# A change to a kernel

A Trainium2 kernel in raw Bass. Each change is traced through the code before it is run; then its result is given, and at the end why.

## The inputs

From the reference program:

~~~python
D_MODEL = 1024
BATCH = 1
SEQ = 512
DEPTH = 1
SG_WIDTH = 512
SG_GROUPS = 8
SG_GROUP_DIM = SG_WIDTH // SG_GROUPS
CHUNK = 128
CV_WIDTH = 512
CV_KERNEL = 31
SB_HEADS = 8
SB_HEAD_DIM = 64
SB_WIDTH = SB_HEADS * SB_HEAD_DIM
Q_BLOCK = 128
N_BRANCH = 3
D_FF = 2816
FFN_KERNEL = 3
IN_COLS = 2 * SG_WIDTH + 2 * CV_WIDTH + 3 * SB_WIDTH + N_BRANCH * D_MODEL
EPS = 1e-6
D_RNN = 1024
N_RNN_BLOCKS = 8
RNN_BLOCK = D_RNN // N_RNN_BLOCKS
CONV_WIDTH = 4
LRU_C = 8.0
HEAD_DIM = 64
N_Q_HEADS = 16
N_KV_HEADS = 4
Q_PER_KV = N_Q_HEADS // N_KV_HEADS
D_ATTN = N_Q_HEADS * HEAD_DIM
D_KV = N_KV_HEADS * HEAD_DIM
WINDOW = 128
BLOCK = 128
ROPE_DIM = HEAD_DIM // 4
ROPE_THETA = 500000.0
NORM_EPS = 1e-6
OFF_RNN_X = 0
OFF_RNN_G = OFF_RNN_X + D_RNN
OFF_Q = OFF_RNN_G + D_RNN
OFF_K = OFF_Q + D_ATTN
OFF_V = OFF_K + D_KV
OFF_ATTN_G = OFF_V + D_KV
OFF_MERGE_R = OFF_ATTN_G + D_ATTN
OFF_MERGE_A = OFF_MERGE_R + D_MODEL
D_IN = OFF_MERGE_A + D_MODEL
_drawn_inputs = setup_inputs
def setup_inputs(seed=0):
    out = dict(first_inputs(seed))
    for name, value in second_inputs(seed + 1).items():
        if name != "x":
            out[name + "_2"] = value
    return out
def setup_inputs(seed=0):
    import zlib
    import numpy as np
    out = dict(_drawn_inputs(seed))
    spreads = {}
    factors = {'sg_ln_g': 4.952,
     'sg_ln_b': 4.713,
     'cv_ln_g': 2.93,
     'cv_ln_b': 3.515,
     'q_norm_g': 7.554,
     'k_norm_g': 7.9,
     'norm_g_2': 8.0,
     'conv_b_2': 5.558,
     'lru_b_a_2': 42.343,
     'lru_b_x_2': 35.286,
     'attn_sinks_2': 38.72,
     'final_norm_g_2': 8.086}
    for name, (base, spread) in spreads.items():
        noise = np.random.default_rng([zlib.crc32(name.encode()), seed]).standard_normal(out[name].shape)
        drawn = base * np.exp(spread * noise) if base else spread * noise
        out[name] = __import__('jax').numpy.asarray(drawn.astype(out[name].dtype))
    for name, factor in factors.items():
        out[name] = (out[name] * factor).astype(out[name].dtype)
    return out
~~~

## The kernel

This version passes the check below. Parts that the changes do not touch are left out, as marked.

~~~python
import math
from contextlib import ExitStack
import concourse.bass as bass
from concourse import mybir
F32 = mybir.dt.float32
F32R = mybir.dt.float32r
ALU = mybir.AluOpType
ACT = mybir.ActivationFunctionType
AX = mybir.AxisListType
P = 128
SEQ = 512
TT = SEQ // P
D = 1024
KD = D // P
W = 512
KW = W // P
CHUNK = 128
CVK = 31
HEADS = 8
DH = 64
D_FF = 2816
NF = D_FF // P
FFK = 3
EPS = 1e-6
BIG = 1e30
RNN_TAPS = 4
KVH = 4
QPK = 4
ROPE_DIM = 16
ROPE_HALF = ROPE_DIM // 2
ROPE_THETA = 500000.0
LRU_C = 8.0
IN_U, IN_VSG, IN_P, IN_G, IN_Q, IN_K, IN_V, IN_GATE = (i * W for i in range(8))
IN2_U, IN2_G, IN2_Q, IN2_KV, IN2_GA, IN2_MR, IN2_MA = 0, 1024, 2048, 3072, 3584, 4608, 5632
U_A = 0
U_B = U_A + 16
U_C = U_B + 12
U_D = U_C + 36
U_E = U_D + 8
U_F = U_E + 2 * NF
U_G = U_F + NF
U_GA = U_G + 12
U_GR = U_GA + 8
U_H = U_GR + 16
U_O = U_H + 32
U_END = U_O + 8
BRANCHES = (0, 2, 1)
DR_A = KD
DR_B = DR_A + 16
DR_C = DR_B + 12
DR_D = DR_C + 48
DR_E = DR_D + KD
DR_F = DR_E + 2 * NF
DR_G = DR_F + KD
DR_GA = DR_G + 12
DR_GR = DR_GA + 8
DR_H = DR_GR + 16
DR_O = DR_H + 32
V_CVW = 0
V_QKG = V_CVW + CVK * KW
V_FW = [128, 128 + NF * 2, 256]
V_CW2 = V_FW[1] + NF * 2
V_LN1 = V_CW2 + RNN_TAPS * KD
V_FB = V_FW[2] + NF * 2
V_BG = V_FB + NF * 2
V_LN2 = V_BG + 3 * KD
V_NG2 = V_LN2 + KD
V_CVB = 384
V_CLG = V_CVB + KW
V_CLB = V_CLG + KW
V_CB2 = V_CLB + KW
V_BA = V_CB2 + KD
V_BX = V_BA + KD
V_LAM = V_BX + KD
V_END = V_LAM + KD
assert V_LN1 + KD == 256 and V_NG2 + KD == 384
S_RTOK = 0
S_SP8 = 4
S_QKS = 16
S_LN = 80
S_ATT = 140
S_FIN = 200
S_NSP8 = 220
N_VEC = 21
def unit_kind(n):
    if n < U_B or U_G <= n < U_GA or n >= U_O:
        return "T"
    if U_C <= n < U_D:
        return "M" if (n - U_C) % 6 < 4 else "T"
    if U_F <= n < U_G:
        return "F"
    return "M"
def program(nc, x, ln1_g, w_in, b_gate, sg_ln_g, sg_ln_b, sg_w, sg_b, w_a_out, cv_w, cv_b, cv_ln_g,
# ... lines 94 to 98 left out
    def at(name, shape, dt, kb):
        size = 4 * math.prod(shape[1:])
        assert base + int(kb * 1024) + size <= 229344, name
        return nc.alloc_sbuf_tensor_at(name, shape, dt, offset=base + int(kb * 1024))
    with ExitStack() as ctx:
        STAGE = at("STAGE", [P, 2, 2048], F32, 0)
        WH = at("WH", [P, 4, 1024], F32R, 16)
        WL = at("WL", [P, 4, 1024], F32R, 32)
        XH = at("XH", [P, KD, SEQ], F32R, 48)
        XL = at("XL", [P, KD, SEQ], F32R, 64)
        IDENT = at("IDENT", [P, P], F32, 80)
        NTRI = at("NTRI", [P, P], F32, 80.5)
        NONE_ = at("NONES", [P, P], F32, 81)
        ONES = at("ONES", [P, P], F32, 81.5)
        MSTR = at("MSTR", [P, 2, P], F32, 82)
        MMIN = at("MMIN", [P, 2, P], F32, 83)
        VEC = at("VEC", [P, 512], F32, 84)
        RBC = at("RBC", [P, SEQ], F32, 86)
        SGB = at("SGB", [P, KW, P], F32, 88)
        SMALL = at("SMALL", [P, 256], F32, 90)
        SS = at("SS", [P, SEQ], F32, 91)
        SQ = at("SQ", [P, SEQ], F32, 93)
        MINC = at("MINC", [P, P], F32, 95)
        SINK = at("SINK", [P, 16], F32, 95.5)
        ROPE = at("ROPE", [P, TT, 16], F32, 95.5625)
        XTOK = at("XTOK", [P, TT, D], F32, 96)
        QK = at("QK", [P, 2, TT, W], F32, 96)
        MERG = at("MERG", [P, KD, SEQ], F32, 96)
        XCM = at("XCM", [P, KD, SEQ], F32, 112)
        QKT = at("QKT", [P, 2, KW, SEQ], F32, 112)
        VATT = at("VATT", [P, TT, W], F32, 128)
        VSG = at("VSG", [P, TT, W], F32, 136)
        TG1 = at("TG1", [P, SEQ], F32, 144)
        CPAD = at("CPAD", [P, KW, 544], F32, 146)
        CACC = at("CACC", [P, KW, SEQ], F32, 155)
        UU = at("UU", [P, KW, SEQ], F32, 163)
        ATT = at("ATT", [P, KW, SEQ], F32, 171)
        SGLN = at("SGLN", [P, 2, W], F32, 171)
        ABUF = at("ABUF", [P, 1280], F32, 179)
        WT = at("WT", [P, 8, P], F32, 184)
        SGW = at("SGW", [P, 8, P], F32, 188)
        BH = at("BH", [P, KW, SEQ], F32R, 179)
        BL = at("BL", [P, KW, SEQ], F32R, 187)
        ROWS = at("ROWS", [P, 4, P], F32, 195)
        E1 = at("E1", [P, 1280], F32, 195)
        SPB = at("SPB", [P, 1280], F32, 200)
        TG0 = at("TG0", [P, SEQ], F32, 205)
        GS = at("GS", [P, 4, SEQ], F32, 195)
        TMPY = at("TMPY", [P, SEQ], F32, 203)
        X1 = at("X1", [P, KD, SEQ], F32, 112)
        MH = at("MH", [P, KD, SEQ], F32R, 128)
        ML = at("ML", [P, KD, SEQ], F32R, 144)
        GF = at("GF", [P, NF, SEQ], F32, 128)
        FH = at("FH", [P, 2, 2, SEQ], F32R, 172)
        FL = at("FL", [P, 2, 2, SEQ], F32R, 180)
        UPB = at("UPB", [P, 4, 516], F32, 188)
        YB = at("YB", [P, 4, SEQ], F32, 197)
        YA = at("YA", [P, KD, SEQ], F32, 96)
        Q2 = at("Q2", [P, TT, D], F32, 128)
        YR = at("YR", [P, KD, SEQ], F32, 128)
        KDUP = at("KDUP", [P, TT, KVH, 2 * DH], F32, 144)
        LRUW = at("LRUW", [P, 2 * KD, P], F32, 144)
# ... lines 161 to 163 left out
        AM = at("AM", [P, 3, P], F32, 182)
        S2 = [at("S2A", [P, 2, 2, 256], F32, 183.5), None]
        PT = at("PT", [P, 2, 2, 2, P], F32, 187.5)
        UP2 = at("UP2", [P, 2, 516], F32, 191.5)
        RT = at("RT", [P, 4, SEQ], F32, 196)
        S2[1] = at("S2B", [P, 2, 2, 256], F32, 195.625)
        RR = [at(f"RR{i}", [P, SEQ], F32, 199.625 + 2 * i) for i in range(2)]
        II = [at(f"II{i}", [P, SEQ], F32, 203.625 + 2 * i) for i in range(2)]
        UC = [at("UC0", [P, SEQ], F32, 80.5), at("UC1", [P, SEQ], F32, 88)]
        GT = at("GT", [P, 2, SEQ], F32, 91)
# ... lines 174 to 177 left out
        FG = at("FG", [P, D], F32, 148)
        TMP2 = at("TMP2", [P, SEQ], F32, 152)
        M2H = at("M2H", [P, KD, SEQ], F32R, 96)
        M2L = at("M2L", [P, KD, SEQ], F32R, 188)
        XT2 = at("XT2", [P, TT, D], F32, 48)
        SQF = at("SQF", [P, D], F32, 64)
        PS = ctx.enter_context(nc.psum_tensor("PS", [P, 8, 512], F32))
        XSCR = nc.dram_tensor("x_channel_major", [P, KD * SEQ], F32, kind="Internal").ap()
        def sem(name):
            return ctx.enter_context(nc.semaphore(name))
        landed = [sem("landed0"), sem("landed1")]
        x_in = [sem(f"x_in{t}") for t in range(TT)]
        vec_in, bc_in, sgw_in = sem("vec_in"), sem("bc_in"), sem("sgw_in")
        xscr_out, xres_in = sem("xscr_out"), sem("xres_in")
        lruw_in, fg_in, stored = sem("lruw_in"), sem("fg_in"), sem("stored")
        consts = sem("consts")
        ss_added = sem("ss_added")
        ss_clear = sem("ss_clear")
        hi_done, lo_done = sem("hi_done"), sem("lo_done")
        unit_done = sem("unit_done")
        drained = sem("drained")
        xt_done = sem("xt_done")
        vec_t, vec_ready = sem("vec_t"), sem("vec_ready")
        wt_t, wt_ready = sem("wt_t"), sem("wt_ready")
        xh_ready, xl_ready, sq_ready = sem("xh_ready"), sem("xl_ready"), sem("sq_ready")
        stat_done, ms_ready, rt_ready, r_ready = (sem("stat_done"), sem("ms_ready"),
                                                  sem("rt_ready"), sem("r_ready"))
        qk_sq, qk_red, qk_ms, qk_rt, qk_ready = (sem("qk_sq"), sem("qk_red"), sem("qk_ms"),
                                                 sem("qk_rt"), sem("qk_ready"))
        qkt_t, qkt_ready = sem("qkt_t"), sem("qkt_ready")
        vg_ready, vg_var, vg_sd, vn_ready = (sem("vg_ready"), sem("vg_var"), sem("vg_sd"),
                                             sem("vn_ready"))
        sg_done, sg_read = sem("sg_done"), sem("sg_read")
        sc_done, ln_ready, sp_ready, tri_done = (sem("sc_done"), sem("ln_ready"), sem("sp_ready"),
                                                 sem("tri_done"))
        min_ready, a_ready, av_done, att_read = (sem("min_ready"), sem("a_ready"), sem("av_done"),
                                                 sem("att_read"))
        tg_act, tg_used = sem("tg_act"), sem("tg_used")
        c_sum, c_mean, c_cent, c_sq, c_ssum, c_var, c_ve, c_sd, c_norm, c_ready = (
            sem("c_sum"), sem("c_mean"), sem("c_cent"), sem("c_sq"), sem("c_ssum"), sem("c_var"),
            sem("c_ve"), sem("c_sd"), sem("c_norm"), sem("c_ready"))
        bh_ready, bl_ready = sem("bh_ready"), sem("bl_ready")
        gs_ready, merged = sem("gs_ready"), sem("merged")
        mh_ready, ml_ready = sem("mh_ready"), sem("ml_ready")
        y_first, y_silu, gf_ready = sem("y_first"), sem("y_silu"), sem("gf_ready")
        y_conv = sem("y_conv")
        fh_ready, fl_ready = sem("fh_ready"), sem("fl_ready")
        rope_ready, rt_t, q2t_ready = sem("rope_ready"), sem("rt_t"), sem("q2t_ready")
        ya_silu = sem("ya_silu")
        uc_first, uc_ready, bd_done = sem("uc_first"), sem("uc_ready"), sem("bd_done")
        gate_ri, tanh_ready, a_exp = sem("gate_ri"), sem("tanh_ready"), sem("a_exp")
        bsq_ready, bsqrt, iu_ready, h_ready = (sem("bsq_ready"), sem("bsqrt"), sem("iu_ready"),
                                               sem("h_ready"))
        yr_ready, yg_sig, yg_ready = sem("yr_ready"), sem("yg_sig"), sem("yg_ready")
        s2_mask, qk2_done, s2_max, s2_exp, s2_ready, pt_t, pt_ready, pv_done, pv_read = (
            sem("s2_mask"), sem("qk2_done"), sem("s2_max"), sem("s2_exp"), sem("s2_ready"),
            sem("pt_t"), sem("pt_ready"), sem("pv_done"), sem("pv_read"))
        c_tap, y_tap = sem("c_tap"), sem("y_tap")
        bh2_ready, bl2_ready, gs2_ready, merged2 = (sem("bh2_ready"), sem("bl2_ready"),
                                                    sem("gs2_ready"), sem("merged2"))
        m2h_ready, m2l_ready = sem("m2h_ready"), sem("m2l_ready")
        x2t_t, x2t_ready, fin_sq, fin_ms, fin_sd, fin_ready = (
            sem("x2t_t"), sem("x2t_ready"), sem("fin_sq"), sem("fin_ms"), sem("fin_sd"),
            sem("fin_ready"))
        vchain, schain, gchain = sem("vchain"), sem("schain"), sem("gchain")
        def staged(n):
            kind, st, u = unit_kind(n), STAGE[:, n // 2 % 2, :], n % 2
            if kind == "M":
                return st.rearrange("p (k c) -> p k c", k=8)[:, :, u * P:(u + 1) * P]
            if kind == "T":
                return st[:, u * 1024:(u + 1) * 1024].rearrange("p (k c) -> p k c", k=2)
            return st.rearrange("p (k c) -> p k c", k=2)[:, :, u * 512:(u + 1) * 512]
        def ring(buf, n):
            k = 8 if unit_kind(n) == "M" else 2
            return buf[:, n % 4, :].rearrange("p (k c) -> p k c", k=k)
        def col(c, n=1):
            return VEC[:, c:c + n]
        def rows(w, r0, nr, c0, ncol):
            return w[0, r0 * P:(r0 + nr) * P, c0:c0 + ncol].rearrange("(k p) c -> p k c", p=P)
        def transfers():
            for c0 in (IN_Q, IN_K, IN_VSG, IN_V):
                for r0 in (0, 4):
                    yield rows(w_in, r0, 4, c0, 512)
            for c0 in (IN_P, IN_G, IN_P + 256, IN_G + 256, IN_U, IN_U + 256):
                yield rows(w_in, 0, 8, c0, 256)
            for b in BRANCHES:
                for quad in range(2):
                    for h in range(2):
                        yield rows(w_in, 0, 8, IN_GATE + b * D + quad * 512 + h * 256, 256)
                    yield rows((w_a_out, w_b_out, w_c_out)[b], 0, 4, quad * 512, 512)
            for m in range(4):
                yield rows(w_out, 0, 8, m * 256, 256)
            for f in range(NF // 2):
                yield rows(w_up, 0, 8, f * 256, 256)
                yield rows(w_up, 0, 8, D_FF + f * 256, 256)
            for kk in range(NF // 2):
                yield rows(w_down, 2 * kk, 2, 0, 1024)
            for c0 in (IN2_Q, IN2_Q + 512, IN2_KV):
                for r0 in (0, 4):
                    yield rows(w_in_2, r0, 4, c0, 512)
# ... lines 278 to 322 left out
        @block.gpsimd
        def _(pool):
            n = 0
            def mask(t, fill, in_value, pattern, base, mult, op):
                nonlocal n
                pool.memset(t, in_value).then_inc(gchain, 1)
                n += 1
                pool.wait_ge(gchain, n)
                pool.affine_select(out=t, in_=t, compare_op=op, fill=fill, base=base,
                                   pattern=pattern, channel_multiplier=mult).then_inc(consts, 1)
            mask(IDENT[:], 0.0, 1.0, [[-1, P]], 0, 1, ALU.is_equal)
            pool.memset(ONES[:], 1.0).then_inc(consts, 1)
            pool.memset(SS[:], 0.0).then_inc(ss_clear, 1)
            mask(MINC[:], 0.0, 1.0, [[1, P]], 0, -1, ALU.is_ge)
            mask(NTRI[:], 0.0, -1.0, [[-1, P]], 0, 1, ALU.is_ge)
            pool.memset(NONE_[:], -1.0).then_inc(consts, 1)
            mask(MSTR[:], 0.0, 1.0, [[0, 2], [1, P]], 0, -1, ALU.is_gt)
            mask(MMIN[:], -BIG, BIG, [[0, 2], [1, P]], 0, -1, ALU.is_gt)
            pool.memset(CPAD[:, :, 0:32], 0.0).then_inc(consts, 1)
            def squares(e):
                for k in range(KD):
                    pool.wait_ge(sq_ready, KD * e + k + 1)
                    if k == 0:
                        pool.wait_ge(ss_clear, e + 1)
                    else:
                        pool.wait_ge(ss_added, KD * e + k)
                    pool.tensor_tensor(SS[:], SS[:], SQ[:], ALU.add).then_inc(ss_added, 1)
                if e < 2:
                    pool.wait_ge(stat_done, e + 1)
                    pool.memset(SS[:], 0.0).then_inc(ss_clear, 1)
            squares(0)
            squares(1)
            pool.wait_ge(merged, KD)
            pool.memset(UPB[:, :, 0:4], 0.0).then_inc(consts, 1)
            squares(2)
            pool.wait_ge(unit_done, U_G)
            pool.memset(AM[:, 0, :], -BIG).then_inc(gchain, 1)
            pool.memset(AM[:, 1:3, :], 0.0).then_inc(gchain, 1)
            n += 2
            pool.wait_ge(gchain, n)
            pool.affine_select(out=AM[:, 1, :], in_=AM[:, 1, :], compare_op=ALU.is_gt, fill=-BIG,
                               base=0, pattern=[[1, P]], channel_multiplier=-1).then_inc(consts, 1)
            pool.affine_select(out=AM[:, 2, :], in_=AM[:, 2, :], compare_op=ALU.is_ge, fill=-BIG,
                               base=0, pattern=[[-1, P]], channel_multiplier=1).then_inc(consts, 1)
            pool.memset(K2T[:, :, 0:P], 0.0).then_inc(consts, 1)
            pool.memset(UP2[:, :, 0:4], 0.0).then_inc(consts, 1)
            for m in range(KD // 2):
                pool.wait_ge(yg_sig, 2 * m + 2)
                pool.tensor_tensor(GT[:], GT[:], UP2[:, :, 4:516], ALU.mult).then_inc(yg_ready, 1)
                pool.wait_ge(yg_ready, m + 1)
                for c in (2 * m, 2 * m + 1):
                    pool.wait_ge(h_ready, c + 1)
                    pool.tensor_tensor(YR[:, c, :], YR[:, c, :], GT[:, c % 2, :], ALU.mult)\
                        .then_inc(yr_ready, 1)
        @block.scalar
        def _(act):
            def vec_rows(c, src):
                n, r = src.shape[0], c
                assert r // P == (r + n - 1) // P
                act.dma_start(ROWS[r % P:r % P + n, r // P, :], src).then_inc(vec_in, 16)
            def r128(v):
                return v.rearrange("(n p) -> n p", p=P)
            def dma_vectors():
                vec_rows(V_LN1, r128(ln1_g[0]))
                for j in range(2):
                    vec_rows(V_FW[j], r128(ffn_conv_w[0, j]))
                vec_rows(V_CW2, conv_w_2[0].rearrange("j (n p) -> (j n) p", p=P))
                vec_rows(V_CVW, cv_w[0].rearrange("j (n p) -> (j n) p", p=P))
                for i, g in enumerate((q_norm_g, k_norm_g)):
                    for h in range(2):
                        act.dma_start(ROWS[V_QKG + i:V_QKG + i + 1, 0, h * DH:(h + 1) * DH], g)\
                           .then_inc(vec_in, 16)
                vec_rows(V_FW[2], r128(ffn_conv_w[0, 2]))
                vec_rows(V_FB, r128(ffn_conv_b[0]))
                vec_rows(V_BG, b_gate[0].rearrange("j (n p) -> (j n) p", p=P))
                vec_rows(V_LN2, r128(ln2_g[0]))
                vec_rows(V_NG2, r128(norm_g_2[0]))
                for c, v in ((V_CVB, cv_b), (V_CLG, cv_ln_g), (V_CLB, cv_ln_b), (V_CB2, conv_b_2),
                             (V_BA, lru_b_a_2), (V_BX, lru_b_x_2), (V_LAM, lru_lambda_2)):
                    vec_rows(c, r128(v[0]))
                return 21
            act.wait_ge(vec_ready, 1)
            assert dma_vectors() == N_VEC
            act.dma_start(SGW[:], sg_w[0].rearrange("g t s -> t g s")).then_inc(sgw_in, 16)
            act.dma_start(SGLN[:, 0, :], sg_ln_g[0].partition_broadcast(P)).then_inc(bc_in, 16)
            act.dma_start(SGLN[:, 1, :], sg_ln_b[0].partition_broadcast(P)).then_inc(bc_in, 16)
            for g in range(8):
                act.dma_start(SGB[g % 2 * DH:(g % 2 + 1) * DH, g // 2, :],
                              sg_b[0, g].partition_broadcast(DH)).then_inc(bc_in, 16)
            act.dma_start(SINK[:], attn_sinks_2[0].partition_broadcast(P)).then_inc(bc_in, 16)
            act.dma_start(ROPE[:], rope.rearrange("(t p) c -> p t c", p=P)).then_inc(bc_in, 16)
            ns = 0
            def link(ins):
                nonlocal ns
                ins.then_inc(schain, 1)
                ns += 1
                act.wait_ge(schain, ns)
            def hi(n, i=0):
                act.wait_ge(landed[n // 2 % 2], 16 * (n // 4 + 1) + 16 * i)
                if n >= 4:
                    act.wait_ge(unit_done, n - 3 + 4 * i)
                act.activation(ring(WH, n), staged(n), ACT.Copy).then_inc(hi_done, 1)
            def feed(e, k, src, g, dr):
                act.wait_ge(drained, dr)
                act.activation(XH[:, k, :], src[:, k, :], ACT.Copy, scale=col(g + k))\
                   .then_inc(xh_ready, 1)
                if KD * e + k > 0:
                    act.wait_ge(ss_added, KD * e + k)
                act.activation(SQ[:], src[:, k, :], ACT.Square).then_inc(sq_ready, 1)
            def roots(e):
                act.wait_ge(ms_ready, 2 * e + 1)
                act.activation(RBC[:], RBC[:], ACT.Sqrt).then_inc(rt_ready, 1)
                act.wait_ge(ms_ready, 2 * e + 2)
                act.activation(SMALL[:, 0:TT], SMALL[:, 0:TT], ACT.Sqrt).then_inc(rt_ready, 1)
# ... lines 437 to 463 left out
            for i in range(12):
# ... lines 465 to 482 left out
                if 0 <= h < HEADS:
                    b0 = 2 + 3 * (h % 2)
                    act.wait_ge(sc_done, h + 1)
                    if h > 0:
                        act.wait_ge(sp_ready, 3 * h)
                    link(act.activation(E1[:], PS[:, b0:b0 + 3, :].rearrange("p b c -> p (b c)")[:, 0:1280],
                                        ACT.Abs))
                    link(act.activation(E1[:], E1[:], ACT.Exp, scale=-1.0))
                    act.activation(E1[:], E1[:], ACT.Ln, bias=1.0).then_inc(ln_ready, 1)
                if i in (2, 3, 6, 7, 8, 9, 10, 11):
# ... lines 493 to 568 left out
            def ff_hi(kk):
                if kk >= 2:
                    act.wait_ge(unit_done, U_F + 2 * kk - 2)
                act.wait_ge(gf_ready, 2 * kk + 2)
                act.activation(FH[:, kk % 2], GF[:, 2 * kk:2 * kk + 2, :], ACT.Copy)\
                   .then_inc(fh_ready, 1)
# ... lines 575 to 583 left out
            lam = SMALL[:, S_SP8:S_SP8 + KD]
            link(act.activation(lam, col(V_LAM, KD), ACT.Exp, scale=-1.0))
            link(act.activation(lam, lam, ACT.Ln, bias=1.0))
            act.activation(SMALL[:, S_NSP8:S_NSP8 + KD], lam, ACT.Copy, scale=-LRU_C)
            link(act.activation(lam, lam, ACT.Copy, scale=LRU_C))
            for i in range(12):
                hi(U_G + i + 4)
            for m in range(KD):
# ... lines 592 to 599 left out
                act.activation(YA[:, m, :], YA[:, m, :], ACT.Silu).then_inc(ya_silu, 1)
            def window_exp(s):
                buf = S2[s % 2]
                act.wait_ge(s2_max, s + 1)
                for par in range(2):
                    for idx in range(2):
                        j = 2 * par + idx
                        act.activation(buf[:, par, idx, :], buf[:, par, idx, :], ACT.Exp,
                                       bias=SMALL[:, S_ATT + 4 + j:S_ATT + 5 + j],
                                       accum_out=SMALL[:, S_ATT + 12 + j:S_ATT + 13 + j])\
                           .then_inc(s2_exp, 1)
                act.activation(SMALL[:, S_ATT + 8:S_ATT + 12], SMALL[:, S_ATT + 8:S_ATT + 12],
                               ACT.Exp).then_inc(s2_exp, 1)
            def window_pt(s):
                act.wait_ge(pt_t, s + 1)
                if s > 0:
                    act.wait_ge(pv_done, s)
                act.activation(PT[:].rearrange("p a b c d -> p (a b c d)"),
                               PS[:, 4:6, :].rearrange("p b c -> p (b c)"), ACT.Copy)\
                   .then_inc(pt_ready, 1)
            def first_tap(c):
                act.wait_ge(drained, DR_GR + 4 * (c // 2) + c % 2 + 1)
                if c >= 2:
                    act.wait_ge(iu_ready, c - 1)
                    act.wait_ge(bsq_ready, c - 1)
                act.activation(UC[c % 2][:], UP2[:, c % 2, 4:516], ACT.Identity,
                               scale=col(V_CW2 + 3 * KD + c), bias=col(V_CB2 + c))\
                   .then_inc(uc_first, 1)
            def rec_sigmoid(c):
                act.wait_ge(bd_done, c + 1)
                if c >= 2:
                    act.wait_ge(h_ready, c - 1)
                act.activation(RR[c % 2][:], PS[:, 2, :], ACT.Sigmoid, bias=col(V_BA + c))\
                   .then_inc(gate_ri, 1)
                act.activation(II[c % 2][:], PS[:, 3, :], ACT.Sigmoid, bias=col(V_BX + c))\
                   .then_inc(gate_ri, 1)
            def rec_exp(c):
                act.wait_ge(gate_ri, 2 * c + 2)
                act.activation(YR[:, c, :], RR[c % 2][:], ACT.Exp,
                               scale=SMALL[:, S_NSP8 + c:S_NSP8 + c + 1]).then_inc(a_exp, 1)
                act.activation(RR[c % 2][:], RR[c % 2][:], ACT.Tanh,
                               scale=SMALL[:, S_SP8 + c:S_SP8 + c + 1]).then_inc(tanh_ready, 1)
            def rec_root(c):
                act.wait_ge(bsq_ready, c + 1)
                act.activation(RR[c % 2][:], RR[c % 2][:], ACT.Sqrt).then_inc(bsqrt, 1)
            act.wait_ge(consts, 13)
            for s in range(16 + 3):
                m, q = divmod(s, 4)
                if s < 16:
                    hi(U_GR + s + 4)
                if 2 <= s < 18:
                    window_pt(s - 2)
                if q in (1, 2) and s < 16:
                    first_tap(2 * m + q - 1)
                if q == 0 and m:
                    rec_sigmoid(2 * m - 1)
                    rec_exp(2 * m - 2)
                    rec_exp(2 * m - 1)
                if s < 16:
                    window_exp(s)
                if q == 1 and m:
                    rec_root(2 * m - 2)
                    rec_root(2 * m - 1)
                if q == 3 and s < 16:
                    rec_sigmoid(2 * m)
                    for c in (2 * m, 2 * m + 1):
                        act.wait_ge(drained, DR_GR + 4 * m + 2 + c % 2 + 1)
                        if c % 2 == 0:
                            act.wait_ge(uc_ready, 2 * m + 2)
                        act.activation(UP2[:, c % 2, 4:516], GT[:, c % 2, :], ACT.Sigmoid)\
                           .then_inc(yg_sig, 1)
            for i in range(8):
                if i == 0:
                    act.wait_ge(qk2_done, 16)
                    for k in range(KD):
                        act.wait_ge(yr_ready, k + 1)
                        act.activation(BH2[:, k, :], YR[:, k, :], ACT.Copy).then_inc(bh2_ready, 1)
                if i == 4:
                    act.wait_ge(unit_done, U_H + 16)
                    act.wait_ge(pv_read, 16)
                    for k in range(KD):
                        act.activation(BH2[:, k, :], YA[:, k, :], ACT.Copy).then_inc(bh2_ready, 1)
                for r in range(4):
                    hi(U_H + 4 * i + r + 4)
                    if r < 2:
                        act.wait_ge(drained, DR_H + 4 * i + r + 1)
                        act.activation(GS2[:, r, :], GS2[:, r, :], ACT.Sigmoid).then_inc(gs2_ready, 1)
                if i >= 4:
                    for m in (2 * i - 8, 2 * i - 7):
                        act.wait_ge(merged2, m + 1)
                        act.activation(M2H[:, m, :], MERG2[:, m, :], ACT.Copy).then_inc(m2h_ready, 1)
            for t in range(TT):
                act.wait_ge(x2t_t, t + 1)
                act.activation(XT2[:, t, :], PS[:, 4 + 2 * (t % 2):6 + 2 * (t % 2), :]
                               .rearrange("p b c -> p (b c)"), ACT.Copy).then_inc(x2t_ready, 1)
            for i in range(4):
                hi(U_O + i + 4)
            for t in range(TT):
                act.wait_ge(drained, DR_O + 4 + t + 1)
                if t:
                    act.wait_ge(fin_sq, t)
                act.activation(SQF[:], XT2[:, t, :], ACT.Square,
                               accum_out=SMALL[:, S_FIN + t:S_FIN + t + 1]).then_inc(fin_sq, 1)
            for t in range(TT):
                act.wait_ge(fin_ms, t + 1)
                act.activation(SMALL[:, S_FIN + t:S_FIN + t + 1], SMALL[:, S_FIN + t:S_FIN + t + 1],
                               ACT.Sqrt).then_inc(fin_sd, 1)
        @block.vector
        def _(dve):
            nv = 0
            def link(ins):
                nonlocal nv
                ins.then_inc(vchain, 1)
                nv += 1
                dve.wait_ge(vchain, nv)
            def lo(n, i=0):
                dve.wait_ge(hi_done, n + 1 + 4 * i)
                dve.tensor_tensor(ring(WL, n), staged(n), ring(WH, n).bitcast(F32), ALU.subtract)\
                   .then_inc(lo_done, 1)
            def feed(e, k, src, g):
                dve.wait_ge(xh_ready, KD * e + k + 1)
                dve.scalar_tensor_tensor(XL[:, k, :], src[:, k, :], col(g + k),
                                         XH[:, k, :].bitcast(F32), ALU.mult, ALU.subtract)\
                   .then_inc(xl_ready, 1)
            def norm(e):
                dve.wait_ge(stat_done, e + 1)
                dve.tensor_scalar(RBC[:], PS[:, 7, :], 1.0 / D, EPS, ALU.mult, ALU.add)\
                   .then_inc(ms_ready, 1)
                dve.tensor_scalar(SMALL[:, 0:TT], PS[:, 6, 0:TT], 1.0 / D, EPS, ALU.mult, ALU.add)\
                   .then_inc(ms_ready, 1)
                dve.wait_ge(rt_ready, 2 * e + 2)
                dve.reciprocal(SMALL[:, 0:TT], SMALL[:, 0:TT]).then_inc(r_ready, 1)
                dve.reciprocal(RBC[:], RBC[:]).then_inc(r_ready, 1)
            def rtok(t):
                return SMALL[:, t:t + 1]
# ... lines 735 to 751 left out
            for n in range(U_A, U_B + 4):
# ... lines 753 to 769 left out
                if n == U_B - 3:
                    dve.wait_ge(qk_rt, 1)
                    link(dve.reciprocal(ssq, ssq))
                    for i in range(2):
                        for tt in range(TT):
# ... lines 775 to 796 left out
            sd = SMALL[:, S_LN + 40:S_LN + 44]
            link(dve.reciprocal(sd, sd))
            for tt in range(TT):
                link(dve.tensor_scalar(VSG[:, tt, :], VSG[:, tt, :],
                                       SMALL[:, S_LN + 24 + 2 * tt:S_LN + 25 + 2 * tt],
                                       SMALL[:, S_LN + 40 + tt:S_LN + 41 + tt],
                                       ALU.subtract, ALU.mult))
                link(dve.tensor_tensor(VSG[:, tt, :], VSG[:, tt, :], SGLN[:, 0, :], ALU.mult))
                dve.tensor_tensor(VSG[:, tt, :], VSG[:, tt, :], SGLN[:, 1, :], ALU.add)\
                   .then_inc(vn_ready, 1)
# ... lines 807 to 827 left out
            def tg_mult(i):
                if i in tg_jobs:
                    k = tg_order.index(i)
                    dve.wait_ge(tg_act, k + 1)
                    dve.tensor_tensor(tg_jobs[i], tg_jobs[i], (TG0, TG1)[i % 2][:], ALU.mult)\
                       .then_inc(tg_used, 1)
# ... lines 834 to 892 left out
            for b in range(3):
                for q in range(2):
                    for r in range(6):
# ... lines 896 to 901 left out
                        if r == 5:
                            for m in range(4):
# ... lines 904 to 910 left out
                                if b:
# ... lines 912 to 916 left out
                                    else:
                                        link(ins)
                        if b < 2 and q == 0 and r == 0:
                            src = (UU, ATT)[b]
# ... lines 921 to 925 left out
                        if b == 1 and q == 1 and r == 5:
                            assert taps_done == CVK * KW
                            dve.wait_ge(c_tap, CVK * KW)
                            link(dve.tensor_tensor(TG1[:], CACC[:, 0, :], CACC[:, 1, :], ALU.add))
                            link(dve.tensor_tensor(TG0[:], CACC[:, 2, :], CACC[:, 3, :], ALU.add))
                            dve.tensor_tensor(TG1[:], TG1[:], TG0[:], ALU.add).then_inc(c_sum, 1)
                        if b == 2 and q == 0 and r == 0:
# ... lines 933 to 946 left out
                        if b == 2 and q == 0 and r == 2:
# ... lines 948 to 950 left out
                            dve.wait_ge(c_sd, 1)
                            link(dve.reciprocal(TG0[:], TG0[:]))
                            for c in range(KW):
                                dve.tensor_tensor(CACC[:, c, :], CACC[:, c, :], TG0[:], ALU.mult)\
# ... lines 955 to 974 left out
            def up_conv(r, f0, i):
                c = r % 2 + (NF if r >= 2 else 0) + 2 * f0 + 2 * i
                dve.wait_ge(y_first, 4 * f0 + r + 1 + 4 * i)
                dve.scalar_tensor_tensor(YB[:, r, :], UPB[:, r, 3:515], VEC[:, bass.ds(V_FW[1] + c, 1)],
                                         YB[:, r, :], ALU.mult, ALU.add).then_inc(y_tap, 1)
                dve.wait_ge(y_tap, 4 * f0 + r + 1 + 4 * i)
                dve.scalar_tensor_tensor(YB[:, r, :], UPB[:, r, 2:514], VEC[:, bass.ds(V_FW[0] + c, 1)],
                                         YB[:, r, :], ALU.mult, ALU.add).then_inc(y_conv, 1)
# ... lines 983 to 1005 left out
            def ff_lo(kk):
                dve.wait_ge(fh_ready, kk + 1)
                dve.tensor_tensor(FL[:, kk % 2], GF[:, 2 * kk:2 * kk + 2, :], FH[:, kk % 2].bitcast(F32),
                                  ALU.subtract).then_inc(fl_ready, 1)
# ... lines 1010 to 1043 left out
            for v, nh in ((Q2[:].rearrange("p t (h d) -> p t h d", d=DH), 16),
# ... lines 1045 to 1054 left out
                dve.tensor_tensor(r_[2], b2, cos, ALU.mult)
                link(dve.tensor_tensor(r_[3], a, sin, ALU.mult))
                dve.tensor_tensor(a, r_[0], r_[1], ALU.subtract).then_inc(rope_ready, 1)
                dve.tensor_tensor(b2, r_[2], r_[3], ALU.add).then_inc(rope_ready, 1)
            dve.wait_ge(rope_ready, 4)
            dve.tensor_copy(KDUP[:, :, :, DH:], KDUP[:, :, :, 0:DH]).then_inc(rope_ready, 1)
            for m in range(KD):
                dve.wait_ge(unit_done, U_GA + m + 1)
                dve.tensor_tensor(YA[:, m, :], PS[:, m % 2, :], RBC[:], ALU.mult).then_inc(drained, 1)
                lo(U_GA + m + 4)
            def window_read(s):
                g, nb = divmod(s, TT)
                dve.wait_ge(pv_done, s + 1)
                ya = YA[:, 2 * g:2 * g + 2, nb * P:(nb + 1) * P]
                dve.tensor_tensor(ya, PS[:, 6, 0:256].rearrange("p (i q) -> p i q", q=P), ya, ALU.mult)\
                   .then_inc(pv_read, 1)
            def att(c, n=4):
                return SMALL[:, S_ATT + c:S_ATT + c + n]
            def window_max(s):
                g, nb = divmod(s, TT)
                buf = S2[s % 2]
                dve.wait_ge(qk2_done, s + 1)
                if s >= 2:
                    dve.wait_ge(pt_t, s - 1)
                mask = AM[:, 1:3, :] if nb else AM[:, 0:3:2, :]
                for par in range(2):
                    dve.tensor_tensor(buf[:, par].rearrange("p i (b c) -> p i b c", b=2),
                                      PS[:, 6 + par, :].rearrange("p (i b c) -> p i b c", i=2, b=2),
                                      mask.unsqueeze(1).broadcast_to([P, 2, 2, P]),
                                      ALU.add).then_inc(s2_mask, 1)
                dve.wait_ge(s2_mask, 2 * s + 2)
                link(dve.tensor_reduce(att(0).rearrange("p (a b) -> p a b", a=2), buf[:], AX.X, ALU.max))
                sink = SINK[:, 4 * g:4 * g + 4].rearrange("p (i a) -> p a i", a=2)
                m2 = att(0).rearrange("p (a b) -> p a b", a=2)
                link(dve.tensor_tensor(m2, m2, sink, ALU.max))
                dve.tensor_scalar(att(4), att(0), -1.0, None, ALU.mult)
                dve.tensor_tensor(att(8).rearrange("p (a b) -> p a b", a=2), sink, m2, ALU.subtract)\
                   .then_inc(s2_max, 1)
            def window_norm(s):
                dve.wait_ge(s2_exp, 5 * s + 5)
                link(dve.tensor_tensor(att(16), att(12), att(8), ALU.add))
                link(dve.reciprocal(att(16), att(16)))
                v = S2[s % 2][:].rearrange("p a b c -> p (a b) c")
                dve.tensor_tensor(v, v, att(16).unsqueeze(2).broadcast_to([P, 4, 256]), ALU.mult)\
                   .then_inc(s2_ready, 1)
            def rec_conv(c):
                dve.wait_ge(uc_first, c + 1)
                for j in (2, 1, 0):
                    ins = dve.scalar_tensor_tensor(
                        UC[c % 2][:], UP2[:, c % 2, 1 + j:1 + j + SEQ], col(V_CW2 + KD * j + c),
                        UC[c % 2][:], ALU.mult, ALU.add)
                    if j:
                        link(ins)
                    else:
                        ins.then_inc(uc_ready, 1)
            def rec_input(c):
                dve.wait_ge(gate_ri, 2 * c + 2)
                dve.tensor_tensor(II[c % 2][:], II[c % 2][:], UC[c % 2][:], ALU.mult)\
                   .then_inc(iu_ready, 1)
            def rec_square(c):
                dve.wait_ge(a_exp, c + 1)
                dve.wait_ge(tanh_ready, c + 1)
                dve.wait_ge(iu_ready, c + 1)
                link(dve.tensor_tensor(UC[c % 2][:], YR[:, c, :], YR[:, c, :], ALU.mult))
                dve.scalar_tensor_tensor(RR[c % 2][:], UC[c % 2][:], 1.0, RR[c % 2][:], ALU.add,
                                         ALU.mult).then_inc(bsq_ready, 1)
            def rec_scan(c):
                dve.wait_ge(bsqrt, c + 1)
                link(dve.tensor_tensor(RR[c % 2][:], RR[c % 2][:], II[c % 2][:], ALU.mult))
                dve.tensor_tensor_scan(YR[:, c, :], YR[:, c, :], RR[c % 2][:], 0.0, ALU.mult, ALU.add)\
                   .then_inc(h_ready, 1)
            dve.wait_ge(consts, 13)
            dve.wait_ge(ya_silu, KD)
            for s in range(19):
                m, q = divmod(s, 4)
                if s < 16:
                    dve.wait_ge(unit_done, U_GR + s + 1)
                    if q < 2:
                        dst = UP2[:, q, 4:516]
                        if m:
                            dve.wait_ge(yg_ready, m)
                    else:
                        dst = GT[:, q - 2, :]
                        if m:
                            dve.wait_ge(yr_ready, 2 * m)
                    dve.tensor_tensor(dst, PS[:, s % 2, :], RBC[:], ALU.mult).then_inc(drained, 1)
                if s >= 3:
                    window_read(s - 3)
                if s < 16:
                    lo(U_GR + s + 4)
                if q == 0 and m:
                    rec_input(2 * m - 2)
                if s < 16:
                    window_max(s)
                if q in (1, 2) and s < 16:
                    rec_conv(2 * m + q - 1)
                if s < 16:
                    window_norm(s)
                if q == 0 and m:
                    rec_input(2 * m - 1)
                    rec_square(2 * m - 2)
                    rec_square(2 * m - 1)
                if q == 1 and m:
                    rec_scan(2 * m - 2)
                    rec_scan(2 * m - 1)
            for i in range(8):
                if i in (0, 4):
                    src = YR if i == 0 else YA
                    if i == 4:
                        dve.wait_ge(pv_read, 16)
                    for k in range(KD):
                        dve.wait_ge(bh2_ready, 2 * i + k + 1)
                        dve.tensor_tensor(BL2[:, k, :], src[:, k, :], BH2[:, k, :].bitcast(F32),
                                          ALU.subtract).then_inc(bl2_ready, 1)
                for r in range(4):
                    n = U_H + 4 * i + r
                    dve.wait_ge(unit_done, n + 1)
                    if r < 2:
                        if i:
                            dve.wait_ge(drained, DR_H + 4 * i + r - 1)
                        dve.tensor_tensor(GS2[:, r, :], PS[:, r, :], RBC[:], ALU.mult)\
                           .then_inc(drained, 1)
                    else:
                        m = 2 * (i % 4) + r - 2
                        dve.wait_ge(gs2_ready, 2 * i + r - 1)
                        dst = MERG2[:, m, :] if i < 4 else TMP2[:]
                        if i >= 4 and m:
                            dve.wait_ge(merged2, m)
                        dve.tensor_tensor(dst, PS[:, r, :], GS2[:, r - 2, :], ALU.mult)\
                           .then_inc(drained, 1)
                        if i >= 4:
                            dve.wait_ge(drained, DR_H + 4 * i + r + 1)
                            dve.tensor_tensor(MERG2[:, m, :], MERG2[:, m, :], TMP2[:], ALU.add)\
                               .then_inc(merged2, 1)
                    lo(n + 4)
                if i >= 4:
                    for m in (2 * i - 8, 2 * i - 7):
                        dve.wait_ge(m2h_ready, m + 1)
                        dve.tensor_tensor(M2L[:, m, :], MERG2[:, m, :], M2H[:, m, :].bitcast(F32),
                                          ALU.subtract).then_inc(m2l_ready, 1)
            for i in range(4):
                lo(U_O + i + 4)
            for c in range(2):
                dve.wait_ge(unit_done, U_O + 4 * c + 4)
                for t in range(TT):
                    dve.wait_ge(x2t_ready, t + 1)
                    v = XT2[:, t, c * 512:c * 512 + 512]
                    dve.tensor_tensor(v, PS[:, 4 * c + t, :], v, ALU.add).then_inc(drained, 1)
            dve.wait_ge(fg_in, 16)
            for t in range(TT):
                s_ = SMALL[:, S_FIN + t:S_FIN + t + 1]
                dve.wait_ge(fin_sq, t + 1)
                dve.tensor_scalar(s_, s_, 1.0 / D, EPS, ALU.mult, ALU.add).then_inc(fin_ms, 1)
            for t in range(TT):
                s_ = SMALL[:, S_FIN + t:S_FIN + t + 1]
                dve.wait_ge(fin_sd, t + 1)
                link(dve.reciprocal(s_, s_))
                dve.scalar_tensor_tensor(XT2[:, t, :], XT2[:, t, :], s_, FG[:], ALU.mult, ALU.mult)\
                   .then_inc(fin_ready, 1)
        @block.tensor
        def _(pe):
            def mm(out_, lhsT, rhs, start, stop):
                return pe.matmul(out_, lhsT, rhs, start=start, stop=stop, skip_group_check=True)
            def split_mm(out_, lh, ll, rh, rl, start, stop):
                mm(out_, lh, rh, start, False)
                mm(out_, lh, rl, False, False)
                return mm(out_, ll, rh, False, stop)
            def unit(n, i=0):
                pe.wait_ge(hi_done, n + 1 + i)
                pe.wait_ge(lo_done, n + 1 + i)
            def cm_unit(n, bank, mh, ml, i=0, ready=None):
                unit(n, i)
                wh, wl = ring(WH, n), ring(WL, n)
                for k in range(KD):
                    if ready:
                        ready(k)
                    last = split_mm(PS[:, bank, :], wh[:, k, :], wl[:, k, :], mh[:, k, :], ml[:, k, :],
                                    k == 0, k == KD - 1)
                last.then_inc(unit_done, 1)
            def quad_unit(n, half, bank0, mh, ml, nk, i=0):
                unit(n, i)
                wh, wl = ring(WH, n), ring(WL, n)
                for m in range(4):
                    for k in range(2):
                        kk = 2 * half + k
                        last = split_mm(PS[:, bank0 + m, :], wh[:, k, m * P:(m + 1) * P],
                                        wl[:, k, m * P:(m + 1) * P], mh[:, kk, :], ml[:, kk, :],
                                        kk == 0, kk == nk - 1)
                last.then_inc(unit_done, 1)
# ... lines 1244 to 1257 left out
            def x_parts(e):
                def ready(k):
                    pe.wait_ge(xh_ready, KD * e + k + 1)
                    pe.wait_ge(xl_ready, KD * e + k + 1)
                return ready
            def stats(e):
                pe.wait_ge(ss_added, KD * (e + 1))
                mm(PS[:, 7, :], ONES[:], SS[:], True, True)
                for t in range(TT):
                    last = mm(PS[:, 6, t:t + 1], SS[:, t * P:(t + 1) * P], ONES[:, 0:1], True, True)
                last.then_inc(stat_done, 1)
            def tr(out_, in_):
                return pe.transpose(out_, in_, IDENT[:])
# ... lines 1271 to 1292 left out
            def head_z(h, c0, n):
                b0 = 2 + 3 * (h % 2)
                return PS[:, b0 + c0 // 512, c0 % 512:c0 % 512 + n]
# ... lines 1296 to 1386 left out
                def ready(k):
                    pe.wait_ge(mh_ready, k + 1)
                    pe.wait_ge(ml_ready, k + 1)
                cm_unit(U_D + m, m % 4, MH, ML, 0, ready if m == 0 else None)
            def up_body(f0, i, first):
                for r in range(4):
                    pe.wait_ge(drained, DR_E + 4 * f0 - 4 + r + 1 + 4 * i)
                    cm_unit(U_E + 4 * f0 + r, r, XH, XL, 4 * i, x_parts(1) if first and r == 0 else None)
                    if first and r == 0:
                        stats(1)
# ... lines 1397 to 1448 left out
            def block_diagonal(c):
                pe.wait_ge(uc_ready, c + 1)
                if c:
                    pe.wait_ge(gate_ri, 2 * c)
                else:
                    pe.wait_ge(lruw_in, 32)
                mm(PS[:, 2, :], LRUW[:, c, :], UC[c % 2][:], True, True)
                mm(PS[:, 3, :], LRUW[:, KD + c, :], UC[c % 2][:], True, True).then_inc(bd_done, 1)
            for s in range(19):
                if s < 16:
# ... lines 1459 to 1507 left out
            def merge_body(i0, i):
                for r in range(4):
                    if i0 == 0 and r >= 2:
                        pe.wait_ge(gate_ri, 2 * KD)
                    elif i0 == 0:
                        pe.wait_ge(drained, DR_H - 1 + r)
# ... lines 1514 to 1519 left out
                        def ready(k):
                            pe.wait_ge(bh2_ready, 2 * i0 + k + 1)
                            pe.wait_ge(bl2_ready, 2 * i0 + k + 1)
# ... lines 1523 to 1537 left out
            def m2_parts(k):
                pe.wait_ge(m2h_ready, k + 1)
                pe.wait_ge(m2l_ready, k + 1)
# ... lines 1541 to 1545 left out
INPUTS = ["x", "ln1_g", "w_in", "b_gate", "sg_ln_g", "sg_ln_b", "sg_w", "sg_b", "w_a_out", "cv_w",
# ... lines 1547 to 1550 left out
def rope_table():
    import numpy as np
    pos = np.arange(SEQ, dtype=np.float32)
    freq = np.float32(ROPE_THETA) ** (-np.arange(0, ROPE_DIM, 2, dtype=np.float32)
                                      / np.float32(ROPE_DIM))
    ang = (pos[:, None] * freq[None, :]).astype(np.float32)
    return np.concatenate([np.cos(ang), np.sin(ang)], axis=1).astype(np.float32)
def kernel(**inputs):
# ... lines 1559 to 1564 left out
    args = [nc.dram_tensor(name, a.shape, mybir.dt.from_np(a.dtype), kind="ExternalInput").ap()
            for name, a in arrays.items()]
    out = nc.dram_tensor("out", inputs["x"].shape, F32, kind="ExternalOutput").ap()
# ... lines 1568 to 1571 left out
~~~

## The check

Each version is built for the chip and then run in the instruction-level simulator with its race detector on. The run must end, and the outputs must be finite and agree with the reference within bounds. A version can fail by a data race, a semaphore race, a deadlock, NaN or inf, wrong values, a read of memory that it has not written, or a refusal by the build. The simulator fills memory that was never written with NaN and refuses most reads of bytes that still belong to an earlier tile.

## Change 1, to the kernel above

~~~diff
--- before.py
+++ after.py
@@ -225,7 +225,7 @@
         rope_ready, rt_t, q2t_ready = sem("rope_ready"), sem("rt_t"), sem("q2t_ready")
         ya_silu = sem("ya_silu")
         uc_first, uc_ready, bd_done = sem("uc_first"), sem("uc_ready"), sem("bd_done")
-        gate_ri, tanh_ready, a_exp = sem("gate_ri"), sem("tanh_ready"), sem("a_exp")
+        gate_ri, tanh_ready, a_exp, a_sq = sem("gate_ri"), sem("tanh_ready"), sem("a_exp"), sem("a_sq")
         bsq_ready, bsqrt, iu_ready, h_ready = (sem("bsq_ready"), sem("bsqrt"), sem("iu_ready"),
                                                sem("h_ready"))
         yr_ready, yg_sig, yg_ready = sem("yr_ready"), sem("yg_sig"), sem("yg_ready")
@@ -369,6 +369,15 @@
             for m in range(KD // 2):
                 pool.wait_ge(yg_sig, 2 * m + 2)
                 pool.tensor_tensor(GT[:], GT[:], UP2[:, :, 4:516], ALU.mult).then_inc(yg_ready, 1)
+                for c in (2 * m, 2 * m + 1):
+                    pool.wait_ge(gate_ri, 2 * c + 2)
+                    pool.tensor_tensor(II[c % 2][:], II[c % 2][:], UC[c % 2][:], ALU.mult)\
+                        .then_inc(iu_ready, 1)
+                for c in (2 * m, 2 * m + 1):
+                    pool.wait_ge(a_exp, c + 1)
+                    pool.wait_ge(iu_ready, c + 1)
+                    pool.tensor_tensor(UC[c % 2][:], YR[:, c, :], YR[:, c, :], ALU.mult)\
+                        .then_inc(a_sq, 1)
                 pool.wait_ge(yg_ready, m + 1)
                 for c in (2 * m, 2 * m + 1):
                     pool.wait_ge(h_ready, c + 1)
@@ -649,14 +658,15 @@
                     hi(U_GR + s + 4)
                 if 2 <= s < 18:
                     window_pt(s - 2)
+                if q == 0 and m:
+                    rec_sigmoid(2 * m - 1)
+                if s < 16:
+                    window_exp(s)
+                if q == 0 and m:
+                    rec_exp(2 * m - 2)
+                    rec_exp(2 * m - 1)
                 if q in (1, 2) and s < 16:
                     first_tap(2 * m + q - 1)
-                if q == 0 and m:
-                    rec_sigmoid(2 * m - 1)
-                    rec_exp(2 * m - 2)
-                    rec_exp(2 * m - 1)
-                if s < 16:
-                    window_exp(s)
                 if q == 1 and m:
                     rec_root(2 * m - 2)
                     rec_root(2 * m - 1)
@@ -1107,19 +1117,14 @@
                         link(ins)
                     else:
                         ins.then_inc(uc_ready, 1)
-            def rec_input(c):
-                dve.wait_ge(gate_ri, 2 * c + 2)
-                dve.tensor_tensor(II[c % 2][:], II[c % 2][:], UC[c % 2][:], ALU.mult)\
-                   .then_inc(iu_ready, 1)
             def rec_square(c):
-                dve.wait_ge(a_exp, c + 1)
+                dve.wait_ge(a_sq, c + 1)
                 dve.wait_ge(tanh_ready, c + 1)
-                dve.wait_ge(iu_ready, c + 1)
-                link(dve.tensor_tensor(UC[c % 2][:], YR[:, c, :], YR[:, c, :], ALU.mult))
                 dve.scalar_tensor_tensor(RR[c % 2][:], UC[c % 2][:], 1.0, RR[c % 2][:], ALU.add,
                                          ALU.mult).then_inc(bsq_ready, 1)
             def rec_scan(c):
                 dve.wait_ge(bsqrt, c + 1)
+                dve.wait_ge(iu_ready, c + 1)
                 link(dve.tensor_tensor(RR[c % 2][:], RR[c % 2][:], II[c % 2][:], ALU.mult))
                 dve.tensor_tensor_scan(YR[:, c, :], YR[:, c, :], RR[c % 2][:], 0.0, ALU.mult, ALU.add)\
                    .then_inc(h_ready, 1)
@@ -1142,21 +1147,18 @@
                     window_read(s - 3)
                 if s < 16:
                     lo(U_GR + s + 4)
-                if q == 0 and m:
-                    rec_input(2 * m - 2)
+                if q == 1 and m:
+                    rec_square(2 * m - 2)
+                    rec_square(2 * m - 1)
                 if s < 16:
                     window_max(s)
+                if q == 2 and m:
+                    rec_scan(2 * m - 2)
+                    rec_scan(2 * m - 1)
+                if s < 16:
+                    window_norm(s)
                 if q in (1, 2) and s < 16:
                     rec_conv(2 * m + q - 1)
-                if s < 16:
-                    window_norm(s)
-                if q == 0 and m:
-                    rec_input(2 * m - 1)
-                    rec_square(2 * m - 2)
-                    rec_square(2 * m - 1)
-                if q == 1 and m:
-                    rec_scan(2 * m - 2)
-                    rec_scan(2 * m - 1)
             for i in range(8):
                 if i in (0, 4):
                     src = YR if i == 0 else YA
~~~

### Trace

1. The diff, hunk by hunk.
 - Semaphores: adds `a_sq`.
 - Pool: in the `for m in range(KD // 2)` loop, between the GT multiply and `pool.wait_ge(yg_ready, m + 1)`, adds II[c%2] *= UC[c%2] (waits `gate_ri`, increments `iu_ready`) and UC[c%2] = YR[:, c]² (waits `a_exp` and `iu_ready`, increments `a_sq`), each for c = 2m, 2m+1.
 - Scalar: order in step s becomes `window_pt`, `rec_sigmoid(2m-1)`, `window_exp(s)`, two `rec_exp`, `first_tap`, `rec_root`.
 - Vector functions: `rec_input` is removed; `rec_square` waits `a_sq` and `tanh_ready` and loses the square, `a_exp` and `iu_ready`; `rec_scan` gains a wait on `iu_ready`.
 - Vector schedule: `rec_square` moves from q==0 to q==1, before `window_max`; `rec_scan` moves from q==1 to q==2, after `window_max`; `rec_conv` comes after `window_norm`.

2. New operands on Pool. II, UC and YR are all SBUF, F32, [P, SEQ]; no PSUM is named, so the Trainium skill's rule in "GPSIMD Engine Reference" that this engine cannot touch PSUM is respected. No space grows. The names `II`, `UC` and `YR` are allocated at the top of the program.

3. Is UC written when Pool reads it for II? Chain for c=0: `first_tap(0)` increments `uc_first`; `rec_conv(0)` ends with `uc_ready`; `block_diagonal(c)` waits `uc_ready, c + 1` and increments `bd_done`; `rec_sigmoid(0)` waits `bd_done, 1` and increments `gate_ri` twice. Pool waits `gate_ri, 2`. Both the II write and the UC write precede it, and the PE read of UC[0] has ended as well, so the later overwrite of UC[0] by the square is also ordered after that read.

4. Same-engine pairs on Pool. II[0] *= UC[0] reads UC[0]; the square then writes UC[0]. Between them stands `pool.wait_ge(iu_ready, c + 1)`: value 1 for c=0, 2 for c=1. `iu_ready` now has Pool as its only incrementer. The GT product is read later, behind `yg_ready, m + 1`. These pairs hold.

5. Does the Scalar engine overwrite UC too early? `first_tap(2)` waits `iu_ready, 1` and `bsq_ready, 1`. The latter comes from `rec_square(0)`, which reads UC[0] after `a_sq, 1`. The read of the square has therefore ended before UC[0] is rewritten. RR[0] is read by `rec_square` after `tanh_ready, 1`, and YR[:,0] is read by Pool after `a_exp, 1`; both stand.

6. First trips on Vector, s = 0 to 3 (m=0). `rec_square` and `rec_scan` do not run. At s=2 and s=3 the drain goes to GT with no `yr_ready` wait since m is 0. `rec_conv(0)` at s=1 and `rec_conv(1)` at s=2 follow `window_norm`, which waits `s2_exp` from `window_exp(s)`; Scalar issues that before `first_tap`, so nothing is circular there. At s=3 Scalar runs `rec_sigmoid(0)` and two `yg_sig` sigmoids; Pool then does its GT multiply, `yg_ready` = 1.

7. s=4 (m=1, q=0). Vector waits `yg_ready, 1`: met. It drains into UP2, runs `window_max(4)`, then `window_norm(4)` waits `s2_exp, 25`. Scalar at s=4: `rec_sigmoid(1)` takes `gate_ri` to 4, `window_exp(4)` waits `s2_max, 5` from the `window_max(4)` just issued, then `rec_exp(0)` and `rec_exp(1)` take `a_exp` and `tanh_ready` to 2. Pool follows: `iu_ready` 1, 2, then `a_sq` 1, 2. It next waits `yg_ready, 1` (met) and stops at `pool.wait_ge(h_ready, c + 1)` with c=0, that is `h_ready` >= 1.

8. s=5 (m=1, q=1). Vector drains into UP2 (`yg_ready, 1` met), runs `rec_square(0)` and `rec_square(1)` on `a_sq` 1 and 2, so `bsq_ready` = 2. `window_max(5)` and `window_norm(5)` follow; Scalar's `window_exp(5)`, then `first_tap(2)` and `rec_root(0)`, `rec_root(1)` raise `uc_first` to 3 and `bsqrt` to 2. `rec_conv(2)` completes. No `rec_scan` has been issued: its condition is now `q == 2`. `h_ready` = 0.

9. s=6 (m=1, q=2). Can the drain at the top of the step go ahead? It takes the branch
 `dst = GT[:, q - 2, :]`, `if m: dve.wait_ge(yr_ready, 2 * m)`, so Vector waits `yr_ready` >= 2. The only increments of `yr_ready` are Pool's `YR[:, c, :] *= GT[:, c % 2, :]`, two per trip. Trip 0 of Pool stands at `h_ready` >= 1 (step 7), with `yr_ready` = 0. `h_ready` is incremented only by `rec_scan`'s `tensor_tensor_scan`, and `rec_scan(0)` is issued at s=6 after that drain, `window_read(3)`, `lo` and `window_max(6)`, on the same Vector stream. Vector waits for Pool, and Pool waits for an instruction behind Vector's own wait.

10. Could anything break the cycle? The Trainium skill's page "PSUM — Partial Sum Buffer" says the Vector and GpSimd queues are strict FIFO, so `rec_scan(0)` cannot pass the blocked drain, nor can Pool skip its `h_ready` wait. In the earlier order `rec_scan(0)` and `rec_scan(1)` ran at s=5, one step before this wait; the move to q==2 put them behind it. Neither semaphore is preset or cleared in the printed lines. The PE lines of the s loop are left out, but they can supply neither: `h_ready` and `yr_ready` have their producers printed in the Vector and Pool blocks.

11. Remaining places, briefly. Step m=4, s=16 to 18, would run `rec_square(6)`, `rec_square(7)` at s=17 and `rec_scan` at s=18, with no drain because s >= 16; it is never reached. `rec_sigmoid(2)` at s=7 waits `h_ready, 1`, and Scalar is held there too, as a consequence.

12. Weighing. Up to s=5 the new Pool accesses are ordered by `gate_ri`, `a_exp`, `iu_ready`, `a_sq` and `bsq_ready`, so no race is seen ahead of the stop. The circular wait at s=6 between `yr_ready, 2` on Vector and `h_ready, 1` on Pool is met on every schedule. The forecast is a deadlock.

Verdict before the run: it deadlocks (chance of passing: 2 in 100).

### Result

The version deadlocked.

~~~text
DeadlockException: Deadlock detected!
simulate(): machine quiescent with 38 timeline(s) still parked — deadlock:
  core 0 I-1636: parked on SemWait { wait: SyncWait { sync_type: semaphore, id: 198, ant_name: Some("s2_max"), wait_mode: sem_ge_imm, wait_value: Some(7), wait_reg: None }, receive_overhead_ns: 8 }
  core 0 I-318: parked on SemWait { wait: SyncWait { sync_type: semaphore, id: 118, ant_name: Some("lo_done"), wait_mode: sem_ge_imm, wait_value: Some(170), wait_reg: None }, receive_overhead_ns: 0 }
  core 0 I-3566: parked on SemWait { wait: SyncWait { sync_type: semaphore, id: 193, ant_name: Some("yr_ready"), wait_mode: sem_ge_imm, wait_value: Some(2), wait_reg: None }, receive_overhead_ns: 7 }
[cut]
~~~

## Trying a fix

Step 9 found it: I-3566, parked on `yr_ready` at 2, is Vector's GT drain at s=6, ahead of `rec_scan(0)`. I-1636 at `s2_max` 7 is Scalar's `window_exp(6)`, behind it. The list is cut. `if q == 2 and m:` is the fault; the scan must precede that drain.

~~~diff
--- before.py
+++ after.py
@@ -1153,5 +1153,5 @@
                 if s < 16:
                     window_max(s)
-                if q == 2 and m:
+                if q == 1 and m:
                     rec_scan(2 * m - 2)
                     rec_scan(2 * m - 1)
~~~

At s=5 the scans follow `window_max(5)`, whose `s2_max` frees `window_exp(5)`; Scalar then reaches `first_tap(2)` and both roots without needing `window_norm(5)`. `h_ready` 2 lets Pool raise `yr_ready` to 2 before s=6. Pool's II and UC work stays ordered by `iu_ready`, `a_sq`, `bsq_ready` and `bsqrt`. The last pair scans at s=17. The remaining risk is a race hidden after s=6 or in the left-out PE order. Chance of passing: 90 in 100.

The patched version passed the check.

The run confirms that with the scans at s=5 the program ends within bounds and no race is reported; the patched version was not run on a chip. The patch cures the fault and adds no wait. It gives up the scan's later step: Vector now waits for `bsqrt` between `window_max(5)` and `window_norm(5)`.

## Why change 1 failed

Waits on one engine's stream pass in program order, so a wait must not depend, directly or through another engine, on an instruction behind it. The rule comes from the code and the skill page on PSUM, which calls the VectorE and GpSimdE queues strict FIFO. Before the change both scans were issued at q==1, a step ahead of the first GT drain that waits for `yr_ready`. A chip would hang too: no other printed line raises either semaphore.

The trace in hindsight. The forecast was right, and by the true cause; step 9 decided it.

Step 11 is false in one clause: "Scalar is held there too". Scalar stops earlier, in `window_exp(6)` at s=6, as the message shows.

The findings in steps 3 to 5 on the Pool multiplies and squares fit the patched version, which keeps those lines and passed the check.

The circular wait stands in printed lines; the PE lines of the s loop are unseen, as step 10 says, and that the run gets as far as s=6 is shown by the message.

To carry over. When a block is moved to a later step of a software-pipelined loop, list each wait on the same engine between its old and new place, and check whether the moved block raises what it waits for, or whether its producer, directly or through other engines, needs the moved block.
